# A change to a kernel

A Trainium2 kernel in Tile. Each change is traced through the code before it is run; then its result is given, and at the end why.

## The inputs

From the reference program:

~~~python
D_MODEL = 1024
BATCH = 1
SEQ = 1024
DEPTH = 1
HEAD_DIM = 64
A_Q_HEADS = 8
A_KV_HEADS = 2
A_WIDTH = A_Q_HEADS * HEAD_DIM
A_KV_WIDTH = A_KV_HEADS * HEAD_DIM
WINDOW = 128
BLOCK = 128
B_WIDTH = 256
B_BLOCKS = 4
B_BLOCK_DIM = B_WIDTH // B_BLOCKS
CONV_WIDTH = 4
LRU_C = 8.0
C_HEADS = 4
C_WIDTH = C_HEADS * HEAD_DIM
DECAY_RANK = 32
AICL_RANK = 32
VRES_RANK = 16
C_SHIFT_WIDTH = 3 * C_WIDTH + DECAY_RANK + AICL_RANK
GN_EPS = 64e-5
D_MIX = A_WIDTH + B_WIDTH + C_WIDTH
SPLIT_SIZES = (A_WIDTH, A_KV_WIDTH, A_KV_WIDTH, A_WIDTH,
               B_WIDTH, B_WIDTH,
               C_SHIFT_WIDTH, C_WIDTH)
D_IN = sum(SPLIT_SIZES)
LN_EPS = 1e-5
ALPHA = (2 * DEPTH) ** 0.25
BETA = (8 * DEPTH) ** -0.25
_first_inputs = first_inputs
_narrow_inputs = first_inputs
DEPTH_2 = 2
N_A = DEPTH_2 // 2
N_B = DEPTH_2 - N_A
N_META = 16
POOL_WINDOWS = (2, 4, 8, 16)
N_POOL_GROUPS = len(POOL_WINDOWS)
POOL_GROUP_DIM = D_MODEL // N_POOL_GROUPS
N_HEADS = 8
QK_NOPE_DIM = 128
def setup_inputs(seed=0):
    out = dict(first_inputs(seed))
    for name, value in second_inputs(seed + 1).items():
        if name != "x":
            out[name + "_2"] = value
    return out
def setup_inputs(seed=0):
    import zlib
    import numpy as np
    out = dict(_drawn_inputs(seed))
    spreads = {}
    factors = {'attn_sinks': 3.326,
     'meta_tokens_2': 3.48,
     'a_norm_2': 3.158,
     'a_scale_2': 3.119,
     'b_norm_2': 8.0,
     'b_q_norm_2': 8.0,
     'kv_norm_2': 8.0,
     'kv_lat_norm_2': 8.0,
     'router_g_bias_2': 22.047,
     'router_e_bias_2': 6.861}
    for name, (base, spread) in spreads.items():
        noise = np.random.default_rng([zlib.crc32(name.encode()), seed]).standard_normal(out[name].shape)
        drawn = base * np.exp(spread * noise) if base else spread * noise
        out[name] = __import__('jax').numpy.asarray(drawn.astype(out[name].dtype))
    for name, factor in factors.items():
        out[name] = (out[name] * factor).astype(out[name].dtype)
    return out
~~~

## The kernel

This version passes the check below. Parts that the changes do not touch are left out, as marked.

~~~python
import itertools
import numpy as np
from contextlib import ExitStack
import concourse.bacc as bacc
import concourse.bass as bass
import concourse.tile as tile
from concourse import mybir
from concourse._compat import with_exitstack
from concourse.bass_utils import run_bass_kernel_spmd
F32 = mybir.dt.float32
F32R = mybir.dt.float32r
BF16 = mybir.dt.bfloat16
I32 = mybir.dt.int32
AF = mybir.ActivationFunctionType
ALU = mybir.AluOpType
AX = mybir.AxisListType
PSUM = bass.MemoryType.PSUM
DRAM = bass.MemoryType.DRAM
D = 1024
S = 1024
NMETA = 16
L = S + NMETA
NT = 9
NE = 32
FE = 256
BIG = 1048576.0
EPS = 1e-6
def rows_of(i):
    return NMETA if i == 0 else 128
def tok0(i):
    return 0 if i == 0 else NMETA + 128 * (i - 1)
BASE_CONST = (("upper", 128), ("tok1", 4 * NT), ("valid", 2 * NT), ("iota", 128))
VECTORS = (("rwkv_w0", 2), ("rwkv_a0", 2), ("rwkv_kk", 2), ("rwkv_ka", 2), ("rwkv_gn_w", 2), ("rwkv_gn_b", 2), ("conv_b", 2),
# ... lines 34 to 74 left out
def moe_rows(lay):
    return (L, 0) if lay == 0 else (S, NMETA)
class Ctx:
    pass
def setup(K, ctx, cst):
    nc, tc = K.nc, K.tc
    K.const = ctx.enter_context(tc.tile_pool(name="const", bufs=1))
    K.small = K.moec = K.work = K.wring = None
    K.dram = ctx.enter_context(tc.tile_pool(name="dram", bufs=1, space=DRAM))
    K.ident = K.const.tile([128, 128], F32, name="ident")
    nc.scalar.dma_start(K.ident, cst["ident"])
    vec = K.const.tile([128, sum(n for _, n in VECTORS)], F32, name="vec")
# ... lines 87 to 93 left out
    base = K.const.tile([128, sum(n for _, n in BASE_CONST)], F32, name="base")
# ... lines 95 to 99 left out
    K.upper_b = K.const.tile([128, 128], BF16, name="upper_b")
    nc.vector.tensor_copy(K.upper_b, K.upper)
    K.ones_b = K.const.tile([128, 128], BF16, name="ones_b")
    nc.vector.memset(K.ones_b, 1.0)
    K.mhalf = K.const.tile([128, 1], F32, name="mhalf")
    nc.vector.memset(K.mhalf, -0.5)
    K.rank8 = K.const.tile([128, 8], F32, name="rank8")
    nc.vector.tensor_scalar(K.rank8, K.iota[:, 0:8], -1.0, 8.0, op0=ALU.mult, op1=ALU.add)
    K.rank4 = K.rank8[:, 4:8]
    K.hn_d = [K.dram.tile([moe_rows(l)[0], D], F32, name=f"hn_d{l}") for l in range(2)]
    K.y_d = [K.dram.tile([2 * moe_rows(l)[0], D], F32, name=f"y_d{l}") for l in range(2)]
CH = 32
NCH = S // CH
HC = 0.5 * float(np.exp(-0.5))
ALPHA = 2.0 ** 0.25
C_Q, C_K, C_V, C_GA, C_XB, C_GB, C_C, C_GC = 0, 512, 640, 768, 1280, 1536, 1792, 2624
FIRST_CONST = (("bones", 128), ("scanm", 256), ("maskg", 128), ("maskw", 256))
# ... lines 117 to 136 left out
def mm3(nc, out, l, r, start=True, stop=True):
    nc.tensor.matmul(out, lhsT=l[0], rhs=r[0], start=start, stop=False)
    nc.tensor.matmul(out, lhsT=l[0], rhs=r[1], start=False, stop=False)
    nc.tensor.matmul(out, lhsT=l[1], rhs=r[0], start=False, stop=stop)
def split(nc, src, hi, lo, scale=None):
    if scale is None:
        nc.scalar.activation(hi, src, AF.Copy)
    else:
        nc.scalar.activation(hi, src, AF.Copy, scale=scale)
    if scale is None:
        nc.vector.tensor_tensor(lo, src, hi.bitcast(F32), op=ALU.subtract)
    else:
        nc.vector.scalar_tensor_tensor(lo, src, scale, hi.bitcast(F32), op0=ALU.mult, op1=ALU.subtract)
GAPS = 1.0, 1.4, 0.5
URGENT = 0
SPLIT_FIRST = 100
class Weave:
    def __init__(w):
        w.t, w.streams, w.n = 0.0, [], 0
    def add(w, prio, gen, wait=0.0):
        w.n += 1
        w.streams.append([prio, w.n, w.t + wait, gen])
        w.streams.sort(key=lambda x: x[:2])
# ... lines 160 to 178 left out
class First:
    def __init__(f, K, cst):
# ... lines 181 to 186 left out
        t = c.tile([128, n], F32, name="cfirst")
# ... lines 188 to 193 left out
        hb = c.tile([128, 6, 2], F32, name="vhb")
# ... lines 195 to 197 left out
        sp = c.tile([128, 2, 2], F32, name="vsp")
# ... lines 199 to 205 left out
        f.e12 = c.tile([128, 1], F32, name="e12")
        nc.vector.memset(f.e12, 1e-12)
        d = K.dram
        f.d_in = d.tile([5, 256, S], F32, name="d_in")
        f.d_op = d.tile([5, 256, S], F32, name="d_op")
        f.d_n = d.tile([4, NCH, 32, 32], F32, name="d_n")
        f.d_z = d.tile([4, NCH, 32, 32], F32, name="d_z")
    def load_x(f):
# ... lines 214 to 217 left out
        for i in range(8):
            x = f.io.tile([128, D], F32, name="x_in", tag="x_in", bufs=4)
            nc.sync.dma_start(x, f.A["x"][0, i * 128:(i + 1) * 128, :])
            for a in range(2):
                tp = f.ps.tile([128, 4, 128], F32, name="tpx", tag=("tpp", "rg")[a])
# ... lines 223 to 229 left out
    def wload(f, cols):
        nc = f.nc
        raw = f.wp.tile([128, 8, 128], F32, name="wraw", tag="wraw", bufs=1)
        m = 0
        for c0, n in cols:
            nc.sync.dma_start(raw[:, :, m:m + n], f.A["w_in"][0][:, c0:c0 + n].rearrange("(j p) c -> p j c", p=128))
            m += n
        hi = f.wp.tile([128, 8, 128], F32R, name="whi", tag="whi", bufs=2)
        lo = f.wp.tile([128, 8, 128], F32R, name="wlo", tag="wlo", bufs=2)
        nc.scalar.activation(hi[:, :, :m], raw[:, :, :m], AF.Copy)
        f.lo_eng.tensor_tensor(lo[:, :, :m], raw[:, :, :m], hi[:, :, :m].bitcast(F32), op=ALU.subtract)
        return hi, lo, m
    def mtiles(f, items):
        nc = f.nc
        nxt = f.wload(items[0][0])
        for k, (cols, make, ready) in enumerate(items):
# ... lines 246 to 251 left out
            for h in range(2):
                while f.have_x < 4 * h + 4 or ready is not None and not ready(h):
                    yield None
                ps = f.ps.tile([128, 512], F32, name="pm", tag="acc", bufs=2)
# ... lines 256 to 263 left out
    def shifted(f, B, mucol, m, then):
        nc, v = f.nc, f.v
        cs = B.tile([128, S + 1], F32, name="cs", tag="cs", bufs=1)
        nc.gpsimd.memset(cs[:, 0:1], 0.0)
        def sink(h, ps):
            nc.scalar.activation(cs[:m, 1 + h * 512:513 + h * 512], ps, AF.Copy)
            if h:
                d = B.tile([128, S], F32, name="csd", tag="csd", bufs=1)
                nc.gpsimd.tensor_tensor(d[:m], cs[:m, 0:S], cs[:m, 1:S + 1], op=ALU.subtract)
                xs = B.tile([128, S], F32, name="xs", tag="xs", bufs=2)
                nc.vector.scalar_tensor_tensor(xs[:m], d[:m], v["mu"][:m, mucol:mucol + 1], cs[:m, 1:S + 1], op0=ALU.mult,
                                               op1=ALU.add)
                then(xs)
        return sink
    def c_items(f, B):
        nc = f.nc
        def low(wl):
            nc.scalar.activation(wl[0:32], wl[0:32], AF.Tanh)
            x3 = [B.tile([96, S], F32R, name=f"x3{i}", bufs=1) for i in range(2)]
            for i, x in enumerate(x3):
                r, o = slice(32 * i, 32 * i + 32), slice(32 - 32 * i, 64 - 32 * i)
                nc.scalar.activation(x[r], wl[r], AF.Copy)
                nc.vector.tensor_tensor(x[o], wl[r], x[r].bitcast(F32), op=ALU.subtract)
                nc.gpsimd.tensor_copy(x[64:96], wl[r])
            f.W.add(1, f.low_rank(B, x3), 12.0)
# ... lines 289 to 291 left out
                def put(xs, n=n, q=q):
                    nc.scalar.dma_start(f.d_in[n, q * 128:(q + 1) * 128, :], xs)
                items.append(([(C_C + c0 + q * 128, 128)], lambda q=q, m0=m0, put=put: f.shifted(B, m0 + q, 128, put), None))
        return items
    def low_rank(f, B, x3):
        nc, v = f.nc, f.v
        w3 = B.tile([96, 2, 256], F32R, name="w3", bufs=1)
        raw = B.tile([96, 2, 256], F32, name="w2", bufs=1)
# ... lines 300 to 303 left out
        for i in range(2):
            for q in range(2):
                o = B.tile([128, S], F32, name="wo", tag="xs", bufs=2)
                for h in range(2):
                    ps = f.ps.tile([128, 512], F32, name="pw", tag=("sc", "oo")[h])
# ... lines 309 to 318 left out
    def prep(f, P, u):
        nc, K, v = f.nc, f.K, f.v
        ts = slice(u * 256, (u + 1) * 256)
        W = [128, 2, 256]
        T = lambda n, b=1: P.tile(W, F32, name="p_" + n, tag="p_" + n, bufs=b)
        bc = lambda n: v[n][:, :, None].to_broadcast(W)
        dr = lambda d, i, j: d[i:j, :, ts].rearrange("n (q p) t -> p n q t", p=128)
        l3 = P.tile([128, 3, 2, 256], F32, name="l3", tag="l3", bufs=2)
        l2 = P.tile([128, 2, 2, 256], F32, name="l2", tag="l2", bufs=1)
# ... lines 328 to 336 left out
        sq = P.tile(W, F32, name="p_sq", tag="p_w", bufs=3)
        nc.scalar.activation(sq, kk, AF.Square)
        yield 0.0, 6.0
        ps = f.ps.tile([128, 512], F32, name="pk", tag="rs")
# ... lines 341 to 344 left out
        t = P.tile(W, F32, name="p_t", tag="p_w", bufs=3)
# ... lines 346 to 351 left out
        ps = f.ps.tile([128, 512], F32, name="pb", tag="rs")
# ... lines 353 to 359 left out
        e = P.tile(W, F32, name="p_e", tag="p_w", bufs=3)
# ... lines 361 to 364 left out
        e2 = P.tile(W, F32, name="p_e2", tag="p_w", bufs=3)
# ... lines 366 to 369 left out
        e3 = P.tile(W, F32, name="p_e3", tag="p_w", bufs=3)
# ... lines 371 to 376 left out
        pn = f.ps.tile([128, 8, 32], F32, name="pn", tag="rc")
# ... lines 378 to 384 left out
        n1 = P.tile([128, 8, 32], F32, name="n1", tag="n1", bufs=1)
# ... lines 386 to 390 left out
    def solve(f, P):
        nc = f.nc
        n = P.tile([128, 32, 32], F32, name="sv_n", tag="sv_n", bufs=1)
        nc.sync.dma_start(n, f.d_n.rearrange("g c s t -> (g c) s t"))
        x = P.tile([128, 32, 32], F32, name="sv_x", tag="sv_x", bufs=1)
        nc.gpsimd.memset(x, 0.0)
        nc.gpsimd.memset(x.rearrange("p j t -> p (j t)")[:, 0::33], 1.0)
        tmp = P.tile([128, 32, 32], F32, name="sv_t", tag="sv_t", bufs=1)
# ... lines 399 to 404 left out
    def chain_init(f, R):
        nc = f.nc
        f.bk = []
        for b in range(2):
            bk = R.tile([128, 4, 4, 2, 32], F32, name=f"bk{b}", bufs=1)
            ar = R.tile([128, 4, 2, 2, 2, 32], F32, name=f"ar{b}", bufs=1)
            zb = R.tile([128, 4, 4, 32], F32, name=f"zb{b}", bufs=1)
            for t in (bk, ar, zb):
                nc.gpsimd.memset(t, 0.0)
            f.bk.append((bk, ar, zb))
        f.S = R.tile([128, 2, 64], F32, name="S0", tag="S", bufs=3)
        nc.vector.memset(f.S, 0.0)
    def chain_load(f, R, g):
# ... lines 418 to 421 left out
        c2 = R.tile([128, 2, 2, 128], F32, name="c2", tag="c2", bufs=1)
        ars = R.tile([128, 2, 2, 128], F32, name="ars", tag="ars", bufs=2)
        bon = R.tile([128, 2, 128], F32, name="bon", tag="bon", bufs=2)
# ... lines 425 to 428 left out
        cv = R.tile([128, 2, 128], F32, name="cv", tag="cv", bufs=1)
# ... lines 430 to 441 left out
        yall = R.tile([128, 4, 64], F32, name="yall", tag="yall", bufs=2)
        return ars, bon, yall, cv
    def chain(f, R):
# ... lines 445 to 448 left out
        def local_a(i):
# ... lines 450 to 452 left out
            st = f.ps.tile([128, 512], F32, name="rs", tag="rs")
            tps = st[:, 0:256].rearrange("p (q k) -> p q k", q=2)
            if c == 0:
# ... lines 456 to 458 left out
                f.vt4 = R.tile([128, 2, 128], F32, name="vt4", tag="vt4", bufs=2)
# ... lines 460 to 462 left out
            X = R.tile([128, 2, 64], F32, name="X", tag="X", bufs=2)
# ... lines 464 to 467 left out
            bkt = R.tile([128, 2, 128], F32, name="bkt", tag="bkt", bufs=2)
            nc.scalar.activation(bkt, tps, AF.Copy)
            return X, bkt
        def local_b(i):
# ... lines 472 to 474 left out
            st = f.ps.tile([128, 512], F32, name="rg", tag="rg")
# ... lines 476 to 479 left out
            ge = R.tile([128, 2, 2, 2, 32], F32, name="ge", tag="ge", bufs=2)
# ... lines 481 to 488 left out
        for i in range(NCH):
# ... lines 490 to 495 left out
            SP = R.tile([128, 2, 64], F32, name="SP", tag="SP", bufs=2)
            with f.first():
                nc.gpsimd.tensor_tensor(SP, S0, f.pc[:, :, i][:, :, None].to_broadcast([128, 2, 64]), op=ALU.mult)
            e = f.ps.tile([128, 512], F32, name="re", tag="rg")[:, 0:64]
# ... lines 500 to 504 left out
            es = R.tile([128, 64], F32, name="es", tag="es", bufs=2)
# ... lines 506 to 514 left out
            d = f.ps.tile([128, 512], F32, name="rd", tag="rc")[:, 0:64]
# ... lines 516 to 525 left out
            s = f.ps.tile([128, 512], F32, name="rx", tag="rs")[:, 0:128].rearrange("p (q v) -> p q v", q=2)
            for q in range(2):
                nc.tensor.matmul(s[:, q, :], lhsT=bkt[:, q, :], rhs=X[:, q, :], start=True, stop=True)
            f.S = R.tile([128, 2, 64], F32, name="S1", tag="S", bufs=3)
# ... lines 530 to 534 left out
            yp = f.ps.tile([128, 512], F32, name="ry", tag="rc")[:, 0:64]
# ... lines 536 to 545 left out
    def chain_out(f, R, g, L):
# ... lines 547 to 549 left out
        W = [128, 4, 64]
        mean = R.tile([128, 4, 1], F32, name="gmean", tag="gmean", bufs=2)
# ... lines 552 to 554 left out
        sq = R.tile(W, F32, name="gsq", tag="yo", bufs=1)
        nc.gpsimd.tensor_tensor(sq, yall, yall, op=ALU.mult)
        var = R.tile([128, 4, 1], F32, name="gvar", tag="gvar", bufs=2)
# ... lines 558 to 562 left out
        yt = f.ps.tile([128, 2, 2, 2, 32], F32, name="yt", tag="tpp")
        for a in range(2):
            nc.tensor.transpose(yt[:, a].rearrange("p q h t -> p (q h t)"), yall[:, 2 * a:2 * a + 2].rearrange("p c v -> p (c v)"), K.ident)
        y = R.tile([128, 2, 2, 2, 32], F32, name="yo", tag="yo", bufs=1)
# ... lines 567 to 577 left out
    def gate(f, cols, m):
        nc = f.nc
        def sink(h, ps):
            t = f.wp.tile([128, 512], F32, name="st", tag="st", bufs=1)
            nc.scalar.activation(t, ps, AF.Tanh, scale=0.5)
            b4 = lambda a: a.rearrange("p (b t) -> p b t", b=4)
            nc.vector.scalar_tensor_tensor(f.y[:, 4 * h:4 * h + 4, m, :], b4(t), 1.0, b4(ps), op0=ALU.add, op1=ALU.mult)
            f.gated.add((m, h))
        return cols, lambda: sink, None
    def lru_item(f, P, q):
        nc = f.nc
        def make():
            xb = P.tile([128, S + 3], F32, name="xb", tag="xb", bufs=1)
            nc.gpsimd.memset(xb[:, 0:3], 0.0)
            def sink(h, ps):
                nc.scalar.activation(xb[:, 3 + h * 512:515 + h * 512], ps, AF.Copy)
                if h:
                    f.xb.append(xb)
            return sink
        return [(C_XB + q * 128, 128)], make, lambda h: f.conv == 2 * q
    def lru(f, P):
        nc, K, v = f.nc, f.K, f.v
        stt = nc.vector.scalar_tensor_tensor
        gw = P.tile([128, 2, 2, 128], F32, name="gw", bufs=1)
        nc.scalar.dma_start(gw, f.A["gw"])
        for q in range(2):
# ... lines 604 to 607 left out
            for h in range(2):
                t0 = h * 512
                T = lambda n, b=1: P.tile([128, 512], F32, name="u_" + n, tag="u_" + n, bufs=b)
# ... lines 611 to 618 left out
                for g in range(2):
                    ps = f.ps.tile([128, 512], F32, name="pg", tag=("sc", "oo")[g])
# ... lines 621 to 640 left out
    def kv_items(f, P):
        nc, K = f.nc, f.K
        f.kh = [P.tile([128, S], F32R, name=f"kh{g}", bufs=1) for g in range(2)]
        f.kl = [P.tile([128, S], F32R, name=f"kl{g}", bufs=1) for g in range(2)]
        f.vt = P.tile([128, 8, 128], F32, name="vtok", bufs=1)
        f.vch = []
        def ksink(h, ps):
            t = slice(h * 512, (h + 1) * 512)
            for g in range(2):
                r = slice(64 * g, 64 * g + 64)
                for o in range(2):
                    w = slice(64 * o, 64 * o + 64)
                    nc.scalar.activation(f.kh[g][w, t], ps[r], AF.Copy)
                    nc.vector.tensor_tensor(f.kl[g][w, t], ps[r], f.kh[g][w, t].bitcast(F32), op=ALU.subtract)
        def vsink(h, ps):
            t = f.wp.tile([128, 512], F32, name="vch", tag="st", bufs=1)
            nc.scalar.activation(t, ps, AF.Copy)
            f.W.add(2, f.v_by_token(h, t), 1.0)
        return [([(C_K, 128)], lambda: ksink, None), ([(C_V, 128)], lambda: vsink, None)]
    def v_by_token(f, h, t):
        nc = f.nc
        tp = f.ps.tile([128, 4, 128], F32, name="tpv", tag="tpp")
        for i in range(4):
            nc.tensor.transpose(tp[:, i, :], t[:, i * 128:(i + 1) * 128], f.K.ident)
        nc.scalar.activation(f.vt[:, 4 * h:4 * h + 4, :], tp, AF.Copy)
        yield 0.43, 0.0
    def q_item(f, m):
        nc = f.nc
        def make():
            def sink(h, ps):
                qT = [f.Q.tile([128, 512], F32R, name=n, tag=n, bufs=3) for n in ("qT0", "qT1")]
                for g in range(2):
                    r, o = slice(64 * g, 64 * g + 64), slice(64 - 64 * g, 128 - 64 * g)
                    nc.scalar.activation(qT[g][r], ps[r], AF.Copy, scale=0.125)
                    nc.vector.scalar_tensor_tensor(qT[g][o], ps[r], 0.125, qT[g][r].bitcast(F32), op0=ALU.mult,
                                                   op1=ALU.subtract)
                f.qT[2 * m + h] = qT
            return sink
        return ([(C_Q + m * 64, 64), (C_Q + 256 + m * 64, 64)], make,
                lambda h: f.scored >= 8 * (m - 1) + 4 * h)
    def swa(f, P):
        nc, K, v = f.nc, f.K, f.v
        W = f.W
        f.scored = 0
        s_of, at = {}, {}
        def scores(b):
# ... lines 687 to 689 left out
            sc = f.ps.tile([128, 2, 256], F32, name="sc", tag="sc")
            s = s_of[b] = P.tile([128, 2, 256], F32, name="s", tag="s", bufs=2)
            sm = P.tile([128, 5, 2], F32, name="sm", tag="sm", bufs=3)
# ... lines 693 to 712 left out
        def turn(b):
            m, n = divmod(b, 8)
            b0 = 1 if n == 0 else 0
            tp = f.ps.tile([128, 2, 2, 128], F32, name="tpp", tag="tpp")
            for g in range(2):
                for c in range(b0, 2):
                    nc.tensor.transpose(tp[:, g, c, :], s_of[b][:, g, c * 128:(c + 1) * 128], K.ident)
            pT = P.tile([128, 2, 2, 128], F32, name="pT", tag="pT", bufs=2)
            nc.scalar.activation(pT[:, :, b0:], tp[:, :, b0:], AF.Copy)
            return pT
        def values(b, pT):
            m, n = divmod(b, 8)
            b0 = 1 if n == 0 else 0
            if n % 2 == 0:
                f.oo = f.ps.tile([128, 2, 128], F32, name="oo", tag="oo")
# ... lines 728 to 753 left out
    def proj(f, tiles):
# ... lines 755 to 759 left out
        for j in range(8):
            tag = ("wraw", "whi", "wlo")[j % 3]
            raw = f.wp.tile([128, D], F32, name="woraw", tag=tag, bufs=1 if j % 3 == 0 else 2)
# ... lines 763 to 769 left out
        for i in range(tiles):
            while f.done <= i or f.ya <= i or not f.lru_done:
                yield None
            yield from f.out_tile(i, [f.wp.tile([128, 8, 128], F32R, name=n, tag=n, bufs=2) for n in ("whi", "wlo")],
                                  lambda: f.ps.tile([128, 512], F32, name="po", tag="acc", bufs=2))
# ... lines 775 to 789 left out
    def out_proj(f, P, started):
        nc, K, A = f.nc, f.K, f.A
        two = lambda: [P.tile([128, 8, 128], F32R, name=n, tag=n, bufs=2) for n in ("yhi", "ylo")]
        ys = two()
        g = P.tile([128, 2, D], F32, name="lng", bufs=1)
        nc.scalar.dma_start(g[:, 0, :], A["ln_g"][0][None, :].to_broadcast([128, D]))
        nc.scalar.dma_start(g[:, 1, :], A["ln_b"][0][None, :].to_broadcast([128, D]))
        for i in range(8):
            if i >= started:
                for n, _ in enumerate(f.out_tile(i, ys or two(), lambda: K.ps_a.tile([128, 512], F32, name="po", tag="acc"))):
# ... lines 800 to 805 left out
            st = P.tile([128, 2, 6], F32, name="bst", tag="bst", bufs=2)
            for c in range(2):
                nc.vector.bn_stats(st[:, c, :], x[:, c * 512:c * 512 + 512])
            mv = P.tile([128, 4], F32, name="mv", tag="mv", bufs=2)
# ... lines 810 to 815 left out
    def run(f, hold, ctx, started):
        nc, tc, K = f.nc, f.tc, f.K
        W = f.W = Weave()
# ... lines 819 to 823 left out
        with ExitStack() as st:
            pool = lambda n, side="left": tc.tile_pool(name=n, bufs=1, side=side, reuse_waits="tile")
            f.ps = st.enter_context(tc.tile_pool(name="ps1", bufs=1, space=PSUM, reuse_waits="tile"))
            f.arena = hold.enter_context(pool("arena")).tile([128, 16384], F32, name="arena", bufs=1)
            f.wp = st.enter_context(pool("wp"))
            f.y = ctx.enter_context(pool("hp", "right")).tile([128, 8, 8, 128], F32, name="yT", bufs=1)
            f.h = [None] + [f.y[:, i].rearrange("p m t -> p (m t)") for i in range(8)]
            f.pc = f.c.tile([128, 2, NCH], F32, name="pc", bufs=1)
# ... lines 832 to 843 left out
                        def prep():
                            for u in range(4):
                                yield from f.prep(P, u)
# ... lines 847 to 866 left out
def first_max(K, v, n, rank, out, tag):
    nc = K.nc
    m = K.small.tile([128, NT, 1], F32, name="fm", tag=tag + "m", bufs=1)
    nc.vector.tensor_reduce(m, v, AX.X, ALU.max)
    eq = K.small.tile([128, NT, n], F32, name="fe", tag=tag + "e", bufs=1)
    nc.vector.tensor_tensor(eq, v, m.to_broadcast([128, NT, n]), op=ALU.is_equal)
    nc.vector.tensor_tensor(eq, eq, rank[:, None, :].to_broadcast([128, NT, n]), op=ALU.mult)
    k = K.small.tile([128, NT, 1], F32, name="fk", tag=tag + "k", bufs=1)
    nc.vector.tensor_reduce(k, eq, AX.X, ALU.max)
    nc.vector.tensor_tensor(out, eq, k.to_broadcast([128, NT, n]), op=ALU.is_equal)
    return m
def moe_consts(K, lay, P):
    nc, A = K.nc, K.A
    wr = P.tile([128, 8, 36], F32, name="wr", bufs=1)
# ... lines 881 to 883 left out
    rb = P.tile([128, 36], F32, name="rb", bufs=1)
    nc.scalar.dma_start(rb[:, 0:4], A["router_g_bias_2"][lay][None, :].to_broadcast([128, 4]))
    nc.scalar.dma_start(rb[:, 4:36], A["router_e_bias_2"][lay][None, :].to_broadcast([128, 32]))
    g = P.tile([128, D], F32, name="fg", bufs=1)
    nc.scalar.dma_start(g, A["ffn_norm_2"][lay][None, :].to_broadcast([128, D]))
    lg = K.moec.tile([128, NT, 36], F32, name="lg", bufs=1)
    nc.vector.memset(lg[:, 0, :], 0.0)
    return wr, rb, g, lg
def moe_front(K, lay, P, i, x, C):
# ... lines 893 to 896 left out
    hT = P.tile([128, 8, 128], F32, name="hT", tag="hT", bufs=2)
    for a in range(2):
        tp = K.ps_f.tile([128, 4, 128], F32, name="tp", tag="f")
# ... lines 900 to 904 left out
    pl = K.ps_f.tile([128, 512], F32, name="pl", tag="f")
# ... lines 906 to 908 left out
    hn = P.tile([128, D], F32, name="hn", tag="hn", bufs=K.hbufs)
# ... lines 910 to 914 left out
def moe_route(K, lay, lg):
    nc = K.nc
    sm, mc = K.small, K.moec
    T = lambda n, sh, p=sm, dt=F32: p.tile([128] + sh, dt, name=n, bufs=1)
# ... lines 919 to 935 left out
    pp = K.ps_a.tile([128, 512], F32, name="pp", tag="acc")
# ... lines 937 to 940 left out
    pc = K.ps_a.tile([128, 512], F32, name="pc", tag="acc")
# ... lines 942 to 958 left out
    R = dict(pos=pos, rhs=rhs, cnt=cnti)
# ... lines 960 to 963 left out
    gate = R["gate"] = mc.tile([128, NT, 2], F32, name="gate")
# ... lines 965 to 973 left out
def slot_table(K, lay, R, pos, P):
    nc = K.nc
    ps = K.ps_a.tile([128, 512], F32, name="pst", tag="acc")
    for j in (1, 0):
        n = 32 * (2 + j)
        for i0, i1 in ((0, 5), (5, NT)):
            sh = [128, i1 - i0, 128]
            oh = K.small.tile([128, 5, 128], BF16, name="poh", tag="poh", bufs=2)
# ... lines 982 to 986 left out
    row, z = (K.small.tile([128, 32], F32, name=n, tag=n, bufs=1) for n in ("trow", "tz"))
    lo = K.small.tile([128, 32], F32, name="tlo", tag="tlo", bufs=1)
# ... lines 989 to 991 left out
    nc.vector.scalar_tensor_tensor(row, row, -1.0, z, op0=ALU.add, op1=ALU.add)
    tab = P.tile([128, 2, 32], I32, name="tab", bufs=1)
    nc.vector.tensor_copy(tab[:, 0], row)
    nc.vector.scalar_tensor_tensor(tab[:, 1], ps[:, 64:96], float(moe_rows(lay)[0]), row, op0=ALU.mult, op1=ALU.add)
    return tab
def load_unit(K, lay, e, k, t):
    nc, A = K.nc, K.A
    one = isinstance(e, int)
    w = lambda n: A[n][lay, e] if one else A[n][lay][bass.ds(e, 1)]
    if k < 2:
        t = t.rearrange("p (q j f) -> p q j f", q=2, j=4)
        for q, n in enumerate(("w_gate_2", "w_up_2")):
            r = w(n).rearrange("(p j) f -> p j f" if one else "o (p j) f -> p (o j) f", j=8)
            nc.sync.dma_start(t[:, q], r[:, 4 * k:4 * k + 4, :])
    else:
        t = t.rearrange("p (j d) -> p j d", j=2)
        nc.sync.dma_start(t, w("w_down_2").rearrange("(j p) d -> p j d" if one else "o (j p) d -> p (o j) d", j=2))
    return t
class Weights:
    def __init__(w, K, lay, P, n):
        w.K, w.lay, w.slots, w.units = K, lay, [], []
        w.extend(P, n)
    def extend(w, P, n):
        w.slots = [(P, f"wu{k}") for k in range(n)] + w.slots
    def tile(w):
        w.slots.append(w.slots.pop(0))
        return w.slots[-1][0].tile([128, 2048], F32, name="wu", tag=w.slots[-1][1], bufs=1)
    def feed(w, n=1):
        for _ in range(n):
            u = len(w.units)
            if u < 3 * NE:
                w.units.append(load_unit(w.K, w.lay, u // 3, u % 3, w.tile()))
def halves(K, src):
    r = []
    for n in ("whi", "wlo"):
        t = K.work.tile([128, 1024], F32R, name=n, tag=n, bufs=4)
        r.append(t.rearrange("p (a b c) -> p a b c", a=src.shape[1], b=src.shape[2]))
    split(K.nc, src, r[0], r[1])
    return r
def gather(K, lay, src, xg):
    K.nc.gpsimd.indirect_dma_start(out=xg, out_offset=None, in_=K.hn_d[lay],
                                   in_offset=bass.IndirectOffsetOnAxis(ap=src, axis=0),
                                   bounds_check=moe_rows(lay)[0] - 1, oob_is_err=False)
    return xg
def expert(K, lay, get, done, xg, dst, y_d):
    nc = K.nc
    xT = [K.work.tile([128, 8, 128], F32R, name=n, tag=n, bufs=2) for n in ("xThi", "xTlo")]
    for a in range(2):
        tp = K.ps_t.tile([128, 4, 128], F32, name="tp", tag="tp")
        for j in range(4):
            nc.tensor.transpose(tp[:, j, :], xg[:, (4 * a + j) * 128:(4 * a + j + 1) * 128], K.ident)
        split(nc, tp, xT[0][:, 4 * a:4 * a + 4, :], xT[1][:, 4 * a:4 * a + 4, :])
    pg = K.ps_m.tile([128, 2, FE], F32, name="pg", tag="pg")
    for b in range(4):
        if b % 2 == 0:
            gu = get(b // 2)
        hi, lo = halves(K, gu[:, :, 2 * (b % 2):2 * (b % 2) + 2, :])
        if b % 2:
            done()
        for i in range(2):
            j = 2 * b + i
            mm3(nc, pg, (xT[0][:, j, :], xT[1][:, j, :]), (hi[:, :, i, :], lo[:, :, i, :]), start=j == 0, stop=j == 7)
    sg = K.work.tile([128, FE], F32, name="sg", tag="sg", bufs=1)
    nc.scalar.activation(sg, pg[:, 0, :], AF.Silu)
    hh = K.work.tile([128, FE], F32, name="hh", tag="hh", bufs=2)
    nc.vector.tensor_tensor(hh, sg, pg[:, 1, :], op=ALU.mult)
    th = K.ps_a.tile([128, 4, 128], F32, name="th", tag="acc")
    for j in range(2):
        nc.tensor.transpose(th[:, j, :], hh[:, j * 128:(j + 1) * 128], K.ident)
    hT = [K.work.tile([128, 2, 128], F32R, name=n, tag=n, bufs=2) for n in ("hhhi", "hhlo")]
    split(nc, th[:, 0:2, :], hT[0], hT[1])
    y = K.work.tile([128, D], F32, name="ye", tag="ye", bufs=2)
    py = K.ps_m.tile([128, 2, 512], F32, name="py", tag="py", bufs=1)
    wd = get(2)
    for j in range(2):
        hi, lo = halves(K, wd[:, j:j + 1, :].rearrange("p o (q d) -> p o q d", q=2))
        for q in range(2):
            mm3(nc, py[:, q], (hT[0][:, j, :], hT[1][:, j, :]), (hi[:, 0, q, :], lo[:, 0, q, :]), start=j == 0, stop=j == 1)
    done()
    nc.scalar.activation(y, py.rearrange("p q d -> p (q d)"), AF.Copy)
    st = nc.gpsimd.indirect_dma_start(out=y_d, out_offset=bass.IndirectOffsetOnAxis(ap=dst, axis=0),
                                      in_=y, in_offset=None, bounds_check=2 * moe_rows(lay)[0] - 1, oob_is_err=False)
    for o in K.scat:
        K.tc.declare_no_dep(st.ins, o.ins, reason="other rows")
    K.scat.append(st)
RING = 11
MORE_AT = 30
def moe_experts(K, lay, lg, w):
    nc, tc = K.nc, K.tc
    pool = K.pool
    y_d = K.y_d[lay]
    with pool("mtab") as K.tabs:
        K.xg = []
        for b in range(2):
            t = K.tabs.tile([128, D], F32, name=f"xg{b}", bufs=1)
            nc.gpsimd.memset(t, 0.0)
            K.xg.append(t)
        with pool("mrt") as K.small:
            R = moe_route(K, lay, lg)
            tab = R["tab"]
        with pool("mexp") as K.work, tc.tile_pool(name="ps_m", bufs=2, space=PSUM, reuse_waits="tile") as K.ps_m:
            K.scat = []
            xg = [gather(K, lay, tab[:, 0, e:e + 1], K.xg[e]) for e in range(2)]
            for e in range(NE):
                if e == MORE_AT:
                    moe_more(K, lay, R, y_d, w)
                    K.scat = []
                expert(K, lay, lambda k: w.units[3 * e + k], w.feed, xg[e], tab[:, 1, e:e + 1], y_d)
                if e + 2 < NE:
                    xg.append(gather(K, lay, tab[:, 0, e + 2:e + 3], K.xg[e % 2]))
    return R["gate"]
def moe_add(K, lay, P, h, gate):
    nc = K.nc
    y_d = K.y_d[lay]
    n = moe_rows(lay)
    yv = y_d.rearrange("(j t) d -> t j d", j=2)
    ys = {}
    def load(i):
        r, t0 = rows_of(i), tok0(i) - n[1]
        ys[i] = P.tile([128, 2, D], F32, name="yc", tag="yc", bufs=K.ybufs)
        nc.sync.dma_start(ys[i][:r], yv[t0:t0 + r])
    for i in range(lay, min(NT, lay + K.ybufs)):
        load(i)
    for i in range(lay, NT):
        r = rows_of(i)
        y = ys.pop(i)
        for j in range(2):
            nc.vector.scalar_tensor_tensor(h[i][:r], y[:r, j], gate[:r, i, j:j + 1], h[i][:r], op0=ALU.mult, op1=ALU.add)
        if i + K.ybufs < NT:
            load(i + K.ybufs)
        yield i
def moe_more(K, lay, R, y_d, w):
    nc, tc = K.nc, K.tc
    n = nc.values_load(R["cnt"][0:1, 0:1], min_val=0, max_val=L)
    wo, xg = w.tile(), w.tile()[:, :D]
    with tc.If(n > 128):
        nblk = (n + 127) // 128
        with K.pool("mov") as K.small:
            pos = K.small.tile([128, 2, NT], F32, name="pos2", bufs=1)
            nc.vector.tensor_copy(pos, R["pos"])
            with tc.For_i(1, nblk, 1) as b:
                nc.vector.tensor_scalar(pos, pos, -128.0, None, op0=ALU.add)
                tab = slot_table(K, lay, R, pos, K.small)
                with tc.For_i(0, NE, 1) as e:
                    K.scat = []
                    get = lambda k: load_unit(K, lay, e, k, wo)
                    nc.gpsimd.memset(xg, 0.0)
                    sd = K.small.tile([128, 2], I32, name="sd", bufs=1)
                    nc.vector.tensor_copy(sd[:, 0:1], tab[:, 0, bass.ds(e, 1)])
                    nc.vector.tensor_copy(sd[:, 1:2], tab[:, 1, bass.ds(e, 1)])
                    expert(K, lay, get, lambda: None, gather(K, lay, sd[:, 0:1], xg), sd[:, 1:2], y_d)
WIN = (2, 4, 8, 16)
ASCALE = float((128 + 64) ** -0.5)
def second_constants():
    f = np.float32
    p = np.arange(128)
    c = {}
    band = np.zeros((128, 4, 128), f)
    halo = np.zeros((128, 4, 16), f)
    band0 = np.zeros((16, 4, 16), f)
    halo0 = np.zeros((16, 4, 16), f)
    for g, w in enumerate(WIN):
        d = p[None, :] - p[:, None]
        band[:, g] = ((d >= 0) & (d < w)) / f(w) - (d == 0)
        d = p[None, :16] + 128 - p[:, None]
        halo[:, g] = (d < w) / f(w)
        halo0[:, g] = halo[112:, g]
        t = np.arange(16)
        d = t[None, :] - t[:, None]
        band0[:, g] = ((d >= 0) & (d < w)) / np.minimum(t + 1, w)[None, :].astype(f) - (d == 0)
    c["band"] = np.concatenate([band, halo], 2)
    z = np.zeros((16, 4, 32), f)
# ... lines 1164 to 1179 left out
def rstd(K, P, src, rows, n, tag):
    nc = K.nc
    junk = P.tile([128, n], BF16, name="jk", tag="jk" + tag, bufs=1)
    ss = P.tile([128, 3], F32, name="ss", tag="ss" + tag, bufs=3)
    nc.scalar.activation(junk[:rows], src, AF.Square, accum_out=ss[:rows, 0:1])
    nc.vector.tensor_scalar(ss[:rows, 1:2], ss[:rows, 0:1], 1.0 / n, EPS, op0=ALU.mult, op1=ALU.add)
    nc.gpsimd.tensor_tensor(ss[:rows, 2:3], ss[:rows, 1:2], K.mhalf[:rows], op=ALU.pow)
    return ss[:rows, 2:3]
def bcast_row(K, P, src, name, n=D):
    t = P.tile([128, n], F32, name=name, bufs=1)
    K.nc.scalar.dma_start(t, src[None, :].to_broadcast([128, n]))
    return t
def load_const(K, P, cst, names):
    o = {}
    for n in names:
        t = P.tile(list(cst[n].shape), F32, name="c" + n, bufs=1)
        K.nc.scalar.dma_start(t, cst[n])
        o[n] = t
    return o
def pool_mixer(K, P, cst, h):
    nc, A = K.nc, K.A
    C = load_const(K, P, cst, ("band", "band0"))
    last = None
    hna = lambda n: P.tile([128, D], F32, name=n, tag="hna", bufs=3)
    sc = hna("asc")
    nc.scalar.dma_start(sc, A["a_scale_2"][0][None, :].to_broadcast([128, D]))
    w = [P.tile([128, 4, 2, 256], F32R, name=n, bufs=1) for n in ("awhi", "awlo")]
# ... lines 1207 to 1215 left out
    for i in range(NT):
# ... lines 1217 to 1220 left out
        pp = [P.tile([128, 8, 128], F32R, name=n, tag=n, bufs=2) for n in ("pphi", "pplo")]
        halo = P.tile([128, 8, 16], F32, name="halo", tag="halo", bufs=2)
        band = C["band0"] if i == 0 else C["band"]
        for j0, j1 in ((0, 3), (3, 6), (6, 8)):
            n = j1 - j0
            ps = K.ps_t.tile([128, 3, 144], F32, name="pb", tag="tp")
# ... lines 1227 to 1234 left out
        for a in range(2):
            ps = K.ps_p.tile([128, 512], F32, name="pa", tag="pa")
# ... lines 1237 to 1244 left out
class Mla:
    def __init__(m, K, cst):
        m.K, m.cst = K, cst
        m.nc, m.A = K.nc, K.A
        m.oT_d = K.dram.tile([8, 128, S], F32, name="oT_d")
        m.h_d = K.dram.tile([S, D], F32, name="h_d")
        v = m.v = K.vec
        m.nc.vector.tensor_scalar(v["b_q_norm_2"], v["b_q_norm_2"], ASCALE, None, op0=ALU.mult)
    def outputs(m, P):
        m.ckT = [P.tile([128, 2, L], F32R, name=n, bufs=1) for n in ("ckhi", "cklo")]
        m.cqT = [P.tile([128, 3, S], F32R, name=n, bufs=1) for n in ("cqhi", "cqlo")]
        m.kr1 = P.tile([128, L], F32R, name="kr1", bufs=1)
        m.krl = P.tile([128, L], F32R, name="krl", bufs=1)
    def gained(m, P, src, k, n, gain, name, bufs=1):
        nc = m.nc
        raw = P.tile([128, k, n], F32, name=name + "r", tag=f"raw{k * n}", bufs=bufs)
        src = src if type(src) is list else [src]
        for a, x in enumerate(src):
            nc.sync.dma_start(raw[:, :, a * n // len(src):(a + 1) * n // len(src)], x)
        w = [P.tile([128, k, n], F32R, name=name + x, tag=name + x, bufs=bufs) for x in ("hi", "lo")]
        for j in range(k):
            split(nc, raw[:, j], w[0][:, j], w[1][:, j], scale=gain[:, j:j + 1])
        return w
    def rope_op(m, P, ps, r, i, nh, out, tag):
        nc = m.nc
        c = m.rope[:r, i, 0][:, None, :].to_broadcast([r, nh, 64])
        u = P.tile([128, nh, 64], F32, name="ru", tag="ru" + tag, bufs=1)
        w = P.tile([128, nh, 64], F32, name="rw", tag="rw" + tag, bufs=1)
        nc.vector.tensor_tensor(u[:r], ps, c, op=ALU.mult)
        for a in range(2):
            s = m.rope[:r, i, 1, 32 * a:32 * a + 32][:, None, :].to_broadcast([r, nh, 32])
            nc.vector.tensor_tensor(w[:r, :, 32 * a:32 * a + 32], ps[:, :, 32 - 32 * a:64 - 32 * a], s, op=ALU.mult)
        sh = [r, nh, 2, 64]
        nc.vector.tensor_tensor(out, u[:r][:, :, None, :].to_broadcast(sh), w[:r][:, :, None, :].to_broadcast(sh), op=ALU.add)
    def front_raw(m, ring):
        m.raw = []
        for src, c in ((m.A["w_dkv_2"], 320), (m.A["b_w_dq_2"][0], 384)):
            for a in range(2):
                raw = ring.tile()[:, :4 * c].rearrange("p (j c) -> p j c", j=4)
                m.nc.sync.dma_start(raw, src[a * 512:(a + 1) * 512].rearrange("(j p) c -> p j c", p=128))
                m.raw.append(raw)
    def front_weights(m, P):
        nc, K, A, v = m.nc, m.K, m.A, m.v
        m.wf = []
        for k, c, gain in ((0, 320, v["kv_norm_2"]), (2, 384, v["b_norm_2"])):
            hi, lo = (P.tile([128, 8, c], F32R, name=f"wf{n}{c}", bufs=1) for n in ("hi", "lo"))
            for a in range(2):
                raw = m.raw[k + a]
                for j in range(4 * a, 4 * a + 4):
                    split(nc, raw[:, j - 4 * a], hi[:, j], lo[:, j], scale=gain[:, j:j + 1])
            m.wf.append((hi, lo))
    def front(m, P, h, tiles):
# ... lines 1297 to 1300 left out
        for i in tiles:
# ... lines 1302 to 1308 left out
            hT = [P.tile([128, 8, 128], F32R, name=n, tag=n, bufs=2) for n in ("hThi", "hTlo")]
            for a in range(2):
                tp = K.ps_t.tile([128, 4, 128], F32, name="tph", tag="tp")
# ... lines 1312 to 1314 left out
            c = K.ps_a.tile([128, 512], F32, name="pc", tag="acc")
# ... lines 1316 to 1319 left out
            if i:
                cq = K.ps_f.tile([128, 512], F32, name="pq", tag="q")
# ... lines 1322 to 1328 left out
    def latents(m, P, i, c, cq):
# ... lines 1330 to 1333 left out
        cn = P.tile([128, 256], F32, name="cn", tag="cn", bufs=2)
        nc.vector.tensor_scalar(cn[:r], c[:r, :256], rk, None, op0=ALU.mult)
        kr = P.tile([128, 1, 2, 64], F32, name="kr", tag="kr", bufs=2)
        m.rope_op(P, c[:r, 256:320].rearrange("p (h d) -> p h d", h=1), r, i, 1, kr[:r], "k")
        tp = K.ps_f.tile([128, 4, 128], F32, name="tpc", tag="t")
# ... lines 1339 to 1347 left out
        qn = P.tile([128, 384], F32, name="qn", tag="qn", bufs=2)
        nc.vector.tensor_scalar(qn, cq[:, :384], rq, None, op0=ALU.mult)
        tp = K.ps_f.tile([128, 4, 128], F32, name="tpq", tag="t")
# ... lines 1351 to 1354 left out
    def k_proj(m, P, hd):
        nc, K = m.nc, m.K
        w = m.gained(P, m.A["w_uk_2"].rearrange("(j p) h d -> p j h d", p=128)[:, :, hd, :], 2, 128, m.v["kv_lat_norm_2"], "uk")
        kn = [P.tile([128, L], F32R, name=n, tag=n, bufs=2) for n in ("knhi", "knlo")]
        for k0, k1 in ((0, 348), (348, 694), (694, 1040)):
            ps = K.ps_a.tile([128, 512], F32, name="pkn", tag="acc")
            for j in range(2):
                mm3(nc, ps[:, :k1 - k0], (w[0][:, j], w[1][:, j]), (m.ckT[0][:, j, k0:k1], m.ckT[1][:, j, k0:k1]),
                    start=j == 0, stop=j == 1)
            split(nc, ps[:, :k1 - k0], kn[0][:, k0:k1], kn[1][:, k0:k1])
        return kn
    def q_weights(m, P, heads, cols, tag):
        src = m.A["b_w_uq_2"][0].rearrange("(j p) h d -> p j h d", p=128)
        return m.gained(P, [src[:, :, hd, cols] for hd in heads], 3, 128, m.v["b_q_norm_2"], tag)
    def q_proj(m, P, w):
        nc, K = m.nc, m.K
        qn = [P.tile([128, S], F32R, name=n, tag=n, bufs=2) for n in ("qnhi", "qnlo")]
        for a in range(2):
            ts = slice(a * 512, (a + 1) * 512)
            ps = K.ps_a.tile([128, 512], F32, name="pqn", tag="acc")
            for j in range(3):
                mm3(nc, ps, (w[0][:, j, 0:128], w[1][:, j, 0:128]), (m.cqT[0][:, j, ts], m.cqT[1][:, j, ts]),
                    start=j == 0, stop=j == 2)
            split(nc, ps, qn[0][:, ts], qn[1][:, ts])
        return qn
    def r_proj(m, P, w, half, qr=None):
        nc, K = m.nc, m.K
        qr = qr or [P.tile([128, S], F32R, name="qr", tag="qr", bufs=3) for _ in range(2)]
        for a in half:
            ts = slice(a * 512, (a + 1) * 512)
            ps = K.ps_a.tile([128, 512], F32, name="pqr", tag="acc")
            for j in range(3):
                mm3(nc, ps, (w[0][:, j], w[1][:, j]), (m.cqT[0][:, j, ts], m.cqT[1][:, j, ts]), start=j == 0, stop=j == 2)
            t = [P.tile([128, 512], F32, name="rt", tag=f"rt{b}", bufs=1) for b in range(2)]
# ... lines 1389 to 1398 left out
    def v_proj(m, P, pr, tiles, part=None):
        nc, K = m.nc, m.K
        if part is None:
# ... lines 1402 to 1404 left out
            part = [P.tile([128, NT, 256], F32R, name=n, tag=n, bufs=2) for n in ("vhi", "vlo")], w
        vt, w = part
        for i in tiles:
            r = rows_of(i)
            ts = slice(tok0(i), tok0(i) + r)
            ps = K.ps_a.tile([128, 512], F32, name="pv", tag="acc")
# ... lines 1411 to 1415 left out
    def attention(m, P):
        nc, K, A, v = m.nc, m.K, m.A, m.v
        mk = P.tile([128, 128], BF16, name="mkb", bufs=1)
        nc.gpsimd.dma_start(mk, m.cst["maskc"])
        idb = P.tile([128, 128], BF16, name="idb", bufs=1)
        nc.vector.tensor_copy(idb, K.ident)
        m.ropeq = P.tile([128, 2, S], F32, name="ropeq", bufs=1)
# ... lines 1423 to 1430 left out
        for hd in range(8):
            for p in range(4):
                pT = [P.tile([128, NT, 256], F32R, name=n, tag=n, bufs=2) for n in ("pThi", "pTlo")]
# ... lines 1434 to 1455 left out
    def values(m, P, hd, p, vt, pT):
        nc, K = m.nc, m.K
        po = K.ps_a.tile([128, 512], F32, name="po", tag="acc")
# ... lines 1459 to 1466 left out
        o = P.tile([128, 256], F32, name="oT", tag="oT", bufs=3)
        nc.scalar.activation(o, po[:, :256], AF.Copy)
        nc.sync.dma_start(m.oT_d[hd, :, p * 256:(p + 1) * 256], o)
    def softmax(m, P, i, qn, qr, kn, mk, idb, pT, q0):
# ... lines 1471 to 1479 left out
        sc = K.ps_s.tile([128, 2, 512], F32, name="sc", tag="sc")
        parts = [sc[:, a, :w] for a, w in enumerate(ch[:2])]
        if i == 8:
            sx = K.ps_a.tile([128, 512], F32, name="sx", tag="acc")
# ... lines 1484 to 1494 left out
        s = P.tile([128, 8], F32, name="ms", tag="ms", bufs=3)
        pw = P.tile([128, L], F32, name="pw", tag="pw", bufs=2)
# ... lines 1497 to 1509 left out
        for j0 in range(0, i + 1, 4):
            j1 = min(j0 + 4, i + 1)
            tp = K.ps_t.tile([128, 4, 128], F32, name="tpP", tag="tp")
# ... lines 1513 to 1515 left out
    def out_proj(m, P, h, then, ring):
        nc, K, A = m.nc, m.K, m.A
        w = [[P.tile([128, D], F32R, name=f"wo{n}{j}", bufs=1) for n in ("hi", "lo")] for j in range(8)]
        for b in range(4):
            raw = ring.tile().rearrange("p (j d) -> p j d", j=2)
# ... lines 1521 to 1524 left out
        for b in range(4):
            y = ring.tile().rearrange("p (j t) -> p j t", j=8)
# ... lines 1527 to 1531 left out
        for i in range(8):
            y = [P.tile([128, 8, 128], F32R, name=n, tag=n, bufs=2) for n in ("oyhi", "oylo")]
# ... lines 1534 to 1537 left out
            for c in range(2):
                cs = slice(c * 512, c * 512 + 512)
                ps = K.ps_a.tile([128, 512], F32, name="po2", tag="acc")
# ... lines 1541 to 1544 left out
def final_norm(K, P, h, out, tiles):
    nc = K.nc
    g = bcast_row(K, P, K.A["final_norm_2"], "fin")
    for i in tiles:
        rs = rstd(K, P, h[i], 128, D, "n")
        o = P.tile([128, D], F32, name="fo", tag="fo", bufs=3)
        nc.vector.scalar_tensor_tensor(o, h[i], rs, g, op0=ALU.mult, op1=ALU.mult)
        nc.sync.dma_start(out[0, (i - 1) * 128:i * 128, :], o)
LAG = 3
STARTED = 2
FEED = 1
def second(K, m, cst, f, hold, hctx, out):
    tc, nc = K.tc, K.nc
    pool = K.pool = lambda n, side="left": tc.tile_pool(name=n, bufs=1, side=side, reuse_waits="tile")
    psum = lambda n, b: tc.tile_pool(name=n, bufs=b, space=PSUM, reuse_waits="tile")
    h = f.h
    h[0] = hctx.enter_context(pool("h0", "right")).tile([128, D], F32, name="h0", bufs=1)
# ... lines 1562 to 1567 left out
    with pool("mc0", "right") as K.moec:
        with pool("pm", "right") as P, psum("ps_f", 2) as K.ps_f, psum("ps_p", 2) as K.ps_p:
            C = moe_consts(K, 0, P)
# ... lines 1571 to 1574 left out
                def step(i, fill):
                    for _ in range(2):
                        for s in (fill, mix if i < NT else None, fronts[i - 1] if i else None):
                            if s is not None:
                                next(s)
# ... lines 1580 to 1585 left out
            hold.close()
            w = Weights(K, 0, rctx.enter_context(pool("wr0")), RING)
            for i in range(8 - LAG, NT + 1):
                w.feed(FEED)
                step(i, None)
            w.feed(RING - FEED * (LAG + 2))
        gate = moe_experts(K, 0, C[3], w)
        m.front_raw(w)
        with pool("fw", "right") as P:
            m.front_weights(P)
            rctx.close()
            O = octx.enter_context(pool("mo"))
# ... lines 1598 to 1604 left out
    with pool("hp2", "right") as H, pool("mc1", "right") as K.moec:
        h = [None] + [H.tile([128, D], F32, name=f"hh{i}", bufs=1) for i in range(1, NT)]
        with pool("wr1") as R:
            w = Weights(K, 1, R, 9)
            K.hbufs = 1
            with pool("mfr", "right") as F, psum("ps_f", 3) as K.ps_f:
                C = moe_consts(K, 1, F)
                with pool("mw") as P:
                    m.out_proj(P, h, lambda i: [None for _ in moe_front(K, 1, F, i, h[i], C)], w)
            with pool("wx") as R:
                w.extend(R, RING - 9)
                w.feed(RING - 9)
                gate = moe_experts(K, 1, C[3], w)
        K.ybufs = 8
# ... lines 1619 to 1621 left out
def tile_model(ctx, tc, A, cst, out):
    K = Ctx()
# ... lines 1624 to 1629 left out
    K.c1 = hold.enter_context(tc.tile_pool(name="c1", bufs=1))
# ... lines 1631 to 1634 left out
_INS = ["x", "w_in", "w_out", "ln_g", "ln_b", "meta_tokens_2", "a_w_2", "a_scale_2", "b_w_dq_2", "b_w_uq_2",
        "b_w_o_2", "w_dkv_2", "w_uk_2", "w_uv_2", "ffn_norm_2", "router_g_2", "router_g_bias_2", "router_e_2",
        "router_e_bias_2", "w_gate_2", "w_up_2", "w_down_2", "final_norm_2"]
def kernel(**inputs):
# ... lines 1639 to 1642 left out
    for name, a in given.items():
        arrays[f"in_{name}"] = a
        A[name] = nc.dram_tensor(f"in_{name}", a.shape, mybir.dt.from_np(a.dtype), kind="ExternalInput").ap()
# ... lines 1646 to 1648 left out
    for name, a in cst.items():
        arrays[f"c_{name}"] = a
        C[name] = nc.dram_tensor(f"c_{name}", a.shape, F32, kind="ExternalInput").ap()
    out = nc.dram_tensor("out", (1, S, D), F32, kind="ExternalOutput").ap()
# ... lines 1653 to 1657 left out
~~~

## The check

Each version is built for the chip and then run in the instruction-level simulator with its race detector on. The run must end, and the outputs must be finite and agree with the reference within bounds. A version can fail by a data race, a semaphore race, a deadlock, NaN or inf, wrong values, a read of memory that it has not written, or a refusal by the build. The simulator fills memory that was never written with NaN and refuses most reads of bytes that still belong to an earlier tile. Tile gives a tile its slot at its first write; tiles of one tag take their slots in the order in which the code first writes them, while other ready work may be reordered; a deadlock over slots is found when the kernel is built. The race detector takes semaphore waits and drains, with what follows from them, as order. Queue order serves between TensorE's matmuls and transposes, except in the row-tile case below; on another engine it does not order a compute instruction's write after an earlier compute instruction's read, whatever the distance. It also counts as data races, when nothing orders them, two engines on one PSUM bank and 32-partition quadrant, reads included; two matmuls from different row tiles of one tiling mode into one bank and quadrant; and two Pool instructions in which different Q7 cores both read or both write the same 16 partitions, the cores being counted from each operand's start partition. A wait on an engine's compute instruction covers its earlier compute instructions. Most reads of SBUF or PSUM bytes last written under another tensor's name are refused, padding included.

## Change 1, to the kernel above

~~~diff
--- before.py
+++ after.py
@@ -1074,8 +1074,8 @@
     for o in K.scat:
         K.tc.declare_no_dep(st.ins, o.ins, reason="other rows")
     K.scat.append(st)
-RING = 11
-MORE_AT = 30
+RING = 10
+MORE_AT = 29
 def moe_experts(K, lay, lg, w):
     nc, tc = K.nc, K.tc
     pool = K.pool
~~~

### Trace

1. Inventory.
 - `RING = 11` becomes 10. It sets the slot count of `Weights(K, 0, ..., RING)` in layer 0 (tags `wu0`..`wu9`, each [128, 2048] F32, 8 KiB per partition), the fill-up `w.feed(RING - FEED * (LAG + 2))`, and in layer 1 `w.extend(R, RING - 9)` and `w.feed(RING - 9)`.
 - `MORE_AT = 30` becomes 29. It moves the call of `moe_more`, which takes two ring tiles by `wo, xg = w.tile(), w.tile()[:, :D]`.

2. Space. One 8 KiB slot fewer per layer, so nothing grows, and the sum needs no forming.

3. Layer 0 fill. `range(8 - LAG, NT + 1)` is i = 5..9, five trips with `w.feed(1)`. Then `w.feed(10 - 5)` adds five. Units 0..9 lie in slots 0..9, because each `tile()` moves the head of `w.slots` to the back. No slot is used twice before the experts start. The count closes at exactly ten.

4. Expert loop, first trips. `expert` calls `done()` at b = 1, b = 3 and after the down weights: three feeds per expert. For e = 0 the first `done()` loads unit 10 into slot 0. Unit 0's last read, `halves(K, gu[...])` at b = 1, is written before that `done()`, so the release of unit 0 does not depend on anything later. The second feed takes slot 1 after unit 1's last halves, and the third takes slot 2 after both reads of `wd`. A ring of ten therefore works here.

5. Middle trip, e = 15. At its start 10 + 45 = 55 units have been issued. Units 45..54 are live or prefetched, exactly ten. The first `done()` issues unit 55 into slot 5, held by unit 45, whose reads are already written. The prefetch is only one unit shorter than before.

6. End of the feed. At the start of e = 28 there are 10 + 84 = 94 units. Two of its feeds issue 94 and 95; the third finds `u < 3 * NE` false with u = 96 and calls no `tile()`. At the start of e = 29, 96 tiles have been taken and the head of `w.slots` is 96 mod 10 = slot 6. Slots 6, 7, 8, 9, 0, ..., 5 hold units 86, 87, 88, 89, 90, ..., 95.

7. Does `moe_more` at e = 29 get two dead slots? The first `w.tile()`, `wo`, takes slot 6, unit 86, which is expert 28's down matrix and was already read. The second, `xg`, takes slot 7, unit 87 = 3 * 29 + 0. Expert 29 reads it through `get(0)`, `w.units[3 * e + k]`, after `moe_more` returns. That slot is not dead.
 For comparison, the old numbers gave 96 mod 11 = 8, units 85 and 86, against expert 30's first unit 90: three units of slack.

8. What does the overlap become? `xg` is first written by `nc.gpsimd.memset(xg, 0.0)` inside the `tc.If`. The slot passes on only when unit 87's tile is released, and that release depends on all its accessors, including expert 29's `halves` at b = 0 and 1. Those stand after the If in the code.

9. Could the scheduler run expert 29's reads of unit 87 first? They write `whi`/`wlo` tiles of `K.work`, tags with four slots. The expert inside the If writes tiles of the same tags earlier in the code, and tiles of one tag are first written in code order. The If is also one unit that outside instructions cannot enter. So expert 29's halves stay behind the If, while the If's memset waits for them. The cycle is closed whatever the value of `n`, as both sides are in the built code.

10. Layer 1. `w.extend(R, 1)` and `w.feed(1)` put a tenth slot at the head. The feeds in `m.out_proj` are left out, so its exact count is not set down; the printed layer 0 decides earlier.

11. Other effects of the moved call. `K.scat = []` after `moe_more` is as before; the gathers for e = 29 and 30 use `K.xg`, not the ring; `R["cnt"]` is ready well before. Nothing else arises from `MORE_AT` itself.

12. Weighing. A data race or overwritten weights would need the slot to be handed over without the release; Tile's releases prevent that, so the waits form a cycle instead. It is certain on every schedule and should be met when the kernel is built: a deadlock over slot `wu7` between `xg`'s memset in `moe_more` and expert 29's reads of unit 87.

Verdict before the run: it deadlocks (chance of passing: 4 in 100).

### Result

The version deadlocked.

~~~text
DeadlockException: Deadlock detected!
Tile wu_10225 (needed by I-10226, InstDMACopy from kernel.py::1284) is waiting for a slot of tag 'wu8' of pool 'wr0' (bufs=1); all of that tag's slots are held by wu_9445.
Tile wu_10227 (needed by I-10228, InstDMACopy from kernel.py::1284) is waiting for a slot of tag 'wu9' of pool 'wr0' (bufs=1); all of that tag's slots are held by wu_9468.
Tile wu_10229 (needed by I-10230, InstDMACopy from kernel.py::1284) is waiting for a slot of tag 'wu0' of pool 'wr0' (bufs=1); all of that tag's slots are held by wu_9509.
Tile wu_10231 (needed by I-10232, InstDMACopy from kernel.py::1284) is waiting for a slot of tag 'wu1' of pool 'wr0' (bufs=1); all of that tag's slots are held by wu_9550.
Tile wu_9741 (needed by I-9742, BassTileConditionalBlock from kernel.py::1127) is waiting for a slot of tag 'wu7' of pool 'wr0' (bufs=1); all of that tag's slots are held by wu_9404.
If the tiles on a line above must be live at the same time, raise bufs= for their tag or give some of them another tag.
  line 1653, in kernel: with tile.TileContext(nc) as tc:
~~~

## Trying a fix

Steps 7 to 9 found it: `wu_9741`, for the conditional block I-9742, is `xg`, waiting for `wu7`; `wu_9404` is unit 87, read by expert 29 behind that block. The four I-DMACopy lines follow from it. Only `xg` needs a home outside the ring, since `wo` takes dead unit 86.

~~~diff
--- before.py
+++ after.py
@@ -1124,5 +1124,5 @@
     nc, tc = K.nc, K.tc
     n = nc.values_load(R["cnt"][0:1, 0:1], min_val=0, max_val=L)
-    wo, xg = w.tile(), w.tile()[:, :D]
+    wo = w.tile()
     with tc.If(n > 128):
         nblk = (n + 127) // 128
@@ -1136,4 +1136,5 @@
                     K.scat = []
                     get = lambda k: load_unit(K, lay, e, k, wo)
+                    xg = K.small.tile([128, D], F32, name="xgm", bufs=1)
                     nc.gpsimd.memset(xg, 0.0)
                     sd = K.small.tile([128, 2], I32, name="sd", bufs=1)
~~~

At e = 29 units 87 to 95 fill nine slots and `wo` takes the tenth, so no live weight is asked for in either layer. The new tile follows the pattern of `sd` and adds 4 KiB per partition to `mov`, against 8 KiB freed by `RING = 10`. `front_raw` then takes slots 7, 8, 9 and 0 after their last reads. A small risk remains in the new tile's placement within the nested loops. Chance of passing: 92 in 100.

The patched version passed the check.

The run confirms that the patched version builds and passes the check, though it was not run on a chip. The patch cures the fault for the check: no live weight slot is borrowed. `RING = 10` and `MORE_AT = 29` both stay. It gives up the sharing of ring space by `xg`, for 4 KiB per partition in `mov`. That layer 1 has 96 units fed by then rests partly on left-out feeds.

## Why change 1 failed

The check's rules decide it: a tile gets its slot at its first write, and tiles of one tag are first written in code order. Unit 87's last reads stand after the If, and are held there by the `K.work` tags that the If's own `expert` writes first. Before the change, both borrowed slots held units whose readers stood earlier in the code.

On a chip. The build stops while the instructions are being ordered, so no program exists and nothing reaches a chip.

The trace in hindsight. The verdict before the first run was right, and step 7 decided it: the slot of unit 87 is the one that `xg` asks for, which the message confirms by tag and by the conditional block. The question in step 9, whether expert 29's reads could run ahead of the If, is settled by the build's refusal, though the message does not name the tags that hold them back. Step 10 rested on left-out lines and drew no verdict from them. The patched version bears the cause out: with `xg` off the ring, both changed constants stand and the build goes through.

To carry over. When a ring's slot count or the place where extra tiles are borrowed from it changes, compute which unit each borrowed slot holds at that point, and check that its last reader stands earlier in the code or, if it stands later, that nothing holds it behind the first write of the tile that borrows the slot.
